# A change to a kernel

A Trainium2 kernel in Tile for eight cores. Each change is traced through the code before it is run; then its result is given, and at the end why.

## The inputs

From the reference program:

~~~python
D_MODEL = 2048
BATCH = 1
SEQ = 1024
DEPTH = 1
MIX_W = D_MODEL
ATT_W = MIX_W // 2
HEAD_DIM = 128
N_ATT_HEADS = ATT_W // HEAD_DIM
CONV_W = MIX_W // 4
CONV_TAPS = 3
POOL_W = MIX_W - ATT_W - CONV_W
POOL_WINDOWS = (2, 4, 8, 16)
POOL_GROUP = POOL_W // len(POOL_WINDOWS)
Q_BLOCK = 128
LN_EPS = 1e-5
DEEPNORM_ALPHA = (2 * DEPTH) ** 0.25
DEEPNORM_BETA = (8 * DEPTH) ** -0.25
IN_WIDTHS = (ATT_W, ATT_W, ATT_W, ATT_W, N_ATT_HEADS,
             CONV_W, CONV_W, CONV_W, CONV_W, POOL_W, POOL_W)
IN_W = sum(IN_WIDTHS)
IN_SPLITS = tuple(sum(IN_WIDTHS[:i + 1]) for i in range(len(IN_WIDTHS) - 1))
kernel_name = "hybrid_fox_shortconv_pool_deepnorm"
_drawn_inputs = setup_float32
def setup_float32(seed: int = 0) -> dict:
    key = jax.random.key(0)
    ks = jax.random.split(key, 10)
    x = jax.random.normal(ks[0], (BATCH, SEQ, D_MODEL), jnp.float32)
    w_in = jax.random.normal(ks[1], (DEPTH, D_MODEL, IN_W), jnp.float32) * D_MODEL ** -0.5
    b_f = jax.random.uniform(ks[2], (DEPTH, N_ATT_HEADS), jnp.float32, 1.0, 4.0)
    conv_w = jax.random.normal(ks[3], (DEPTH, CONV_TAPS, CONV_W), jnp.float32) * CONV_TAPS ** -0.5
    pool_w = jax.random.normal(ks[4], (DEPTH, len(POOL_WINDOWS), POOL_GROUP, POOL_GROUP),
                               jnp.float32) * POOL_GROUP ** -0.5
    pool_scale = 1.0 + 0.1 * jax.random.normal(ks[5], (DEPTH, POOL_W), jnp.float32)
    w_out = jax.random.normal(ks[6], (DEPTH, MIX_W, D_MODEL), jnp.float32) * (
        MIX_W ** -0.5 * DEEPNORM_BETA)
    ln_g = 1.0 + 0.1 * jax.random.normal(ks[7], (DEPTH, D_MODEL), jnp.float32)
    ln_b = 0.02 * jax.random.normal(ks[8], (DEPTH, D_MODEL), jnp.float32)
    return {"x": x, "w_in": w_in, "b_f": b_f, "conv_w": conv_w, "pool_w": pool_w,
            "pool_scale": pool_scale, "w_out": w_out, "ln_g": ln_g, "ln_b": ln_b}
def setup_float32(seed=0):
    import zlib
    import numpy as np
    out = dict(_drawn_inputs(seed))
    spreads = {}
    factors = {'pool_scale': 4.361, 'ln_b': 2.873}
    for name, (base, spread) in spreads.items():
        noise = np.random.default_rng([zlib.crc32(name.encode()), seed]).standard_normal(out[name].shape)
        drawn = base * np.exp(spread * noise) if base else spread * noise
        out[name] = __import__('jax').numpy.asarray(drawn.astype(out[name].dtype))
    for name, factor in factors.items():
        out[name] = (out[name] * factor).astype(out[name].dtype)
    return out
def setup_inputs():
    return {k: jnp.asarray(v).astype(jnp.bfloat16) for k, v in setup_float32(0).items()}
~~~

## The kernel

This version passes the check below.

~~~python
import numpy as np
import ml_dtypes
import concourse.bass as bass
import concourse.tile as tile
from concourse import mybir
from concourse.libnrt import (
    TRN2_NUM_CORES_PER_NODE,
    PhysicalAddress,
    get_dma_mask_from_physical,
    logical_to_physical_core_id,
)
BF = mybir.dt.bfloat16
F32 = mybir.dt.float32
ALU = mybir.AluOpType
ACTF = mybir.ActivationFunctionType
ALPHA = 2.0 ** 0.25
SCALE = 128 ** -0.5
NEG = -1.0e30
def input_shard_spec():
    return {}
def _tables():
    bf = ml_dtypes.bfloat16
    idt = np.arange(128)
    ident = np.eye(128, dtype=np.float32)
    upper = (idt[:, None] <= idt[None, :]).astype(np.float32)
    cb = np.concatenate([ident, upper, np.ones((128, 128), np.float32)], 1).astype(bf)
    mask = np.where(idt[None, :] <= idt[:, None], 0.0, NEG).astype(np.float32)
    group = (idt[:, None] % 32 == idt[None, :] % 32).astype(np.float32) * 0.25
    cf = np.concatenate([mask, group], 1).astype(np.float32)
    band = np.zeros((8, 128, 3, 128), np.float32)
    tp = idt[:, None]
    t = idt[None, :]
    for r in range(8):
        w = (2, 4, 8, 16)[r // 2]
        inw = (tp <= t) & (tp > t - w)
        band[r, :, 0] = inw / np.minimum(t + 1, w) - (tp == t)
        band[r, :, 1] = inw / float(w) - (tp == t)
        band[r, :, 2] = ((tp - 128) > t - w) / float(w)
    return cb, cf, band.reshape(8, 128, 384).astype(bf)
def kernel(tc, ins, outs):
    nc = tc.nc
    x, w_in, w_out = ins["x"], ins["w_in"], ins["w_out"]
    out = outs[0]
    cb_np, cf_np, band_np = _tables()
    cb_d = nc.inline_tensor(cb_np, name="cb_tab")
    cf_d = nc.inline_tensor(cf_np, name="cf_tab")
    band_d = nc.inline_tensor(band_np, name="band_tab")
    nc.scalar.preload_act_table_set("natural_log_exp_and_others")
    ps = nc.sync.partition_id()
    def mm(*a, **k):
        return tc.keep_in_program_order(nc.tensor.matmul(*a, **k))
    def tp(*a, **k):
        return tc.keep_in_program_order(nc.tensor.transpose(*a, **k))
    pa = nc.scalar.partition_id()
    w3 = w_in[0].rearrange("(k p) n -> p k n", p=128)
    with (
        tc.sbuf_pool(name="over", bufs=1) as ovp,
        tc.tile_pool(name="dr", bufs=1, space=bass.MemoryType.DRAM) as drp,
        tc.sbuf_pool(name="const", bufs=1) as cpool,
        tc.sbuf_pool(name="work", bufs=2) as wp,
        tc.psum_pool(name="ps", bufs=1) as pp,
    ):
        yrA = [cpool.tile([128, 8, 32], BF, name=f"yrA{p}") for p in range(4)]
        yrB = [cpool.tile([128, 8, 32], BF, name=f"yrB{p}") for p in range(4)]
        ysA = [cpool.tile([128, 8, 32], BF, name=f"ysA{p}") for p in range(4)]
        ysB = [cpool.tile([128, 8, 32], BF, name=f"ysB{p}") for p in range(4)]
        og = [drp.tile([256, 2048], BF, name=f"og{p}") for p in range(2)]
        ogs = [None, None] + [cpool.tile([128, 8, 512], BF, name=f"ogs{p}") for p in (2, 3)]
        for t in ogs[2:]:
            nc.gpsimd.memset(t[:], 0.0)
        xn = [cpool.tile([128, 16, 256], BF, name=f"xn{p}") for p in range(4)]
        osrc = [cpool.tile([128, 512], BF, name=f"osrc{p}") for p in range(4)]
        xs = [ovp.tile([128, 2048], BF, name=f"xs{b}", offset=b * 4096) for b in range(8)]
        wpu = ovp.tile([128, 16, 128], BF, name="wpu", offset=32768)
        wpuT = ovp.tile([128, 16, 128], BF, name="wpuT", offset=32768 + 4096)
        wo = [ovp.tile([128, 8, 2048], BF, name="wo0", offset=0), ovp.tile([128, 8, 2048], BF, name="wo1", offset=32768)]
        cb = cpool.tile([128, 384], BF, name="cb")
        cf = cpool.tile([128, 256], F32, name="cf")
        wnat = cpool.tile([128, 16, 385], BF, name="wnat")
        wq = cpool.tile([128, 16, 128], BF, name="wq")
        wk = cpool.tile([128, 16, 128], BF, name="wk")
        wc1 = cpool.tile([128, 16, 128], BF, name="wc1")
        wc2 = cpool.tile([128, 16, 128], BF, name="wc2")
        pw = cpool.tile([128, 64], BF, name="pw")
        psc = cpool.tile([128, 64], BF, name="psc")
        bf_t = cpool.tile([128, 1], BF, name="bf_t")
        band = cpool.tile([128, 384], BF, name="band")
        cw = cpool.tile([128, 3], BF, name="cw")
        xres = cpool.tile([128, 4, 512], BF, name="xres")
        gb = cpool.tile([128, 2, 512], BF, name="gb")
        ident, upper, ones = cb[:, 0:128], cb[:, 128:256], cb[:, 256:384]
        maskt, grp = cf[:, 0:128], cf[:, 128:256]
        def ldx(eng, b):
            eng.dma_start(out=xs[b][:], in_=x[0, b * 128:(b + 1) * 128, :])
        warm = ovp.tile([128, 512], BF, name="warm", offset=40960)
        nc.vector.memset(warm[:], 0.0)
        nc.scalar.dma_start(out=cb[:], in_=cb_d[:, :])
        ldx(nc.sync, 0)
        ldx(nc.sync, 1)
        nc.scalar.dma_start(out=wk[:], in_=w3[:, :, bass.ds(pa * 128 + 1024, 128)])
        ldx(nc.sync, 2)
        ldx(nc.sync, 3)
        nc.scalar.dma_start(out=wq[:], in_=w3[:, :, bass.ds(pa * 128, 128)])
        nc.sync.dma_start(out=wc1[:, :, 0:64], in_=w3[:, :, bass.ds(ps * 64 + 4616, 64)])
        nc.sync.dma_start(out=wc1[:, :, 64:128], in_=w3[:, :, bass.ds(ps * 64 + 4104, 64)])
        nc.sync.dma_start(out=wpu[:], in_=w3[:, :, bass.ds((ps // 2) * 128 + 6152, 128)])
        nc.sync.dma_start(out=pw[:], in_=ins["pool_w"][0, bass.ds(ps // 2, 1), :, bass.ds((ps % 2) * 64, 64)].rearrange("g c d -> (g c) d"))
        nc.sync.dma_start(out=psc[:], in_=ins["pool_scale"][0:1, bass.ds(ps * 64, 64)].broadcast_to([128, 64]))
        nc.sync.dma_start(out=wc2[:, :, 0:64], in_=w3[:, :, bass.ds(ps * 64 + 5128, 64)])
        nc.sync.dma_start(out=wc2[:, :, 64:128], in_=w3[:, :, bass.ds(ps * 64 + 5640, 64)])
        nc.sync.dma_start(out=cw[64:128, :], in_=ins["conv_w"][0, :, bass.ds(ps * 64, 64)].rearrange("j c -> c j"))
        nc.sync.dma_start(out=wnat[:, :, 0:128], in_=w3[:, :, bass.ds(ps * 128 + 2048, 128)])
        nc.sync.dma_start(out=wnat[:, :, 192:256], in_=w3[:, :, bass.ds(ps * 64 + 6664, 64)])
        nc.sync.dma_start(out=wnat[:, :, 384:385], in_=w3[:, :, bass.ds(ps + 4096, 1)])
        nc.sync.dma_start(out=wnat[:, :, 256:384], in_=w3[:, :, bass.ds(ps * 128 + 3072, 128)])
        nc.sync.dma_start(out=bf_t[:], in_=ins["b_f"][0:1, bass.ds(ps, 1)].broadcast_to([128, 1]))
        nc.sync.dma_start(out=cf[:], in_=cf_d[:, :])
        nc.sync.dma_start(out=band[:], in_=band_d[bass.ds(ps, 1), :, :].rearrange("r p c -> (r p) c"))
        for b in range(4, 8):
            ldx(nc.sync, b)
        wo_att = w_out[0, 0:1024, :].rearrange("(r p) n -> p r n", p=128)
        wo_cv = w_out[0, 1024:1536, :].rearrange("(r p) n -> p r n", p=64)
        wo_pl = w_out[0, 1536:2048, :].rearrange("(r p) n -> p r n", p=64)
        xv = x[0].rearrange("(p ri) d -> ri p d", p=4)
        qT = cpool.tile([128, 1024], BF, name="qT")
        kT = cpool.tile([128, 1024], BF, name="kT")
        nat = cpool.tile([128, 8, 192], BF, name="nat")
        ncb = cpool.tile([128, 1024], F32, name="ncb")
        uT = cpool.tile([128, 1026], BF, name="uT")
        nc.vector.memset(uT[64:128, 0:2], 0.0)
        epst = cpool.tile([128, 1], F32, name="epst")
        nc.vector.memset(epst[:], 1e-5)
        onet = cpool.tile([128, 1], F32, name="onet")
        nc.vector.memset(onet[:], 1.0)
        cwf = cpool.tile([128, 3], F32, name="cwf")
        bfn = cpool.tile([128, 1], F32, name="bfn")
        with tc.collective(
            replica_groups=[list(range(8))],
            shared_outs=[t[:] for t in yrA + yrB + og + ogs[2:]],
            sems=12,
        ) as cc:
            def tr(b):
                p, hb = b // 2, b % 2
                for h in range(2):
                    pt = pp.tile([128, 8, 128], BF, name=f"xtp{b}_{h}", tag="pp", bufs=3)
                    for k in range(8):
                        tp(pt[:, k, :], xs[b][:, (h * 8 + k) * 128:(h * 8 + k + 1) * 128], ident)
                    dst = xn[p][:, h * 8:(h + 1) * 8, hb * 128:(hb + 1) * 128]
                    if h == 0:
                        nc.vector.tensor_copy(dst, pt[:])
                    else:
                        nc.scalar.copy(dst, pt[:])
            def foldT():
                pws = cpool.tile([128, 64], BF, name="pws")
                nc.vector.tensor_mul(pws[:], pw[:], psc[:])
                for h in range(2):
                    pt = pp.tile([128, 8, 128], BF, name=f"wpt{h}", tag="pp", bufs=3)
                    for k in range(8):
                        tp(pt[:, k, :], wpu[:, h * 8 + k, :], ident)
                    if h == 0:
                        nc.vector.tensor_copy(wpuT[:, 0:8], pt[:])
                    else:
                        nc.scalar.copy(wpuT[:, 8:16], pt[:])
                return pws
            def foldM(pws):
                for h in range(2):
                    pw_ps = pp.tile([128, 8, 64], F32, name=f"pwps{h}", tag="pp", bufs=3)
                    for k in range(8):
                        mm(pw_ps[:, k, :], lhsT=wpuT[:, h * 8 + k, :], rhs=pws[:], start=True, stop=True)
                    if h == 0:
                        nc.vector.tensor_copy(wnat[:, h * 8:(h + 1) * 8, 128:192], pw_ps[:])
                    else:
                        nc.scalar.copy(wnat[:, h * 8:(h + 1) * 8, 128:192], pw_ps[:])
                nc.vector.tensor_copy(bfn[:], bf_t[:])
            def silu(dst, e, g, one):
                nc.scalar.activation(e, g, ACTF.Exp, scale=-1.0)
                nc.scalar.activation(e, e, ACTF.Ln, bias=one)
                nc.scalar.activation(e, e, ACTF.Exp, scale=-1.0)
                nc.vector.tensor_mul(dst, g, e)
            ncds, sgps, uhs, yps = {}, {}, {}, {}
            def nat_mm(b):
                p, hb = b // 2, b % 2
                acc = pp.tile([128, 512], F32, name=f"nat{b}", tag="pp", bufs=3)
                for k in range(16):
                    mm(acc[:, 0:385], lhsT=xn[p][:, k, hb * 128:hb * 128 + 128], rhs=wnat[:, k, :],
                                     start=(k == 0), stop=(k == 15))
                z = wp.tile([128, 1], F32, name="z")
                nc.vector.tensor_add(z[:], acc[:, 384:385], bfn[:])
                za = wp.tile([128, 1], F32, name="za")
                nc.vector.scalar_tensor_tensor(za[:], z[:], -1.0, z[:], ALU.mult, ALU.min)
                nc.scalar.activation(za[:], za[:], ACTF.Exp)
                nc.scalar.activation(za[:], za[:], ACTF.Ln, bias=onet[:])
                eg = wp.tile([128, 192], F32, name="eg")
                sgp = wp.tile([128, 192], BF, name="sgp", bufs=4)
                nc.scalar.copy(nat[:, b, :], acc[:, 0:192])
                silu(sgp[:], eg[:], acc[:, 192:384], onet[:])
                sgps[b] = sgp
                nl = wp.tile([128, 1], F32, name="nl")
                nc.vector.tensor_scalar(nl[:], z[:], -1.0, 0.0, ALU.mult, ALU.max)
                nc.vector.tensor_add(nl[:], nl[:], za[:])
                hi = wp.tile([128, 1], BF, name="hi")
                nc.vector.tensor_copy(hi[:], nl[:])
                hif = wp.tile([128, 1], F32, name="hif")
                nc.vector.tensor_copy(hif[:], hi[:])
                lo = wp.tile([128, 1], F32, name="lo")
                nc.vector.tensor_sub(lo[:], nl[:], hif[:])
                uh = wp.tile([128, 2, 128], BF, name="uh", bufs=3)
                nc.vector.tensor_scalar(uh[:, 0], upper, hif[:], None, ALU.mult)
                nc.vector.tensor_scalar(uh[:, 1], upper, lo[:], None, ALU.mult)
                uhs[b] = uh
            def nat_p0(b):
                uh = uhs[b]
                cps = pp.tile([128, 512], F32, name=f"cps{b}", tag="sm", bufs=2)
                mm(cps[:, 0:128], lhsT=ones, rhs=uh[:, 0], start=True, stop=False)
                mm(cps[:, 0:128], lhsT=ones, rhs=uh[:, 1], start=False, stop=True)
                sl = slice(b * 128, (b + 1) * 128)
                if b == 0:
                    nc.vector.tensor_copy(ncb[:, sl], cps[:, 0:128])
                else:
                    nc.vector.tensor_scalar(ncb[:, sl], cps[:, 0:128], ncb[:, b * 128 - 1:b * 128], None, ALU.add)
                ncd = wp.tile([128, 128], F32, name="ncd", bufs=4)
                nc.vector.tensor_add(ncd[:], ncb[:, sl], maskt)
                ncds[b] = ncd
                zp = pp.tile([128, 512], F32, name=f"zp{b}", tag="sm", bufs=2)
                bd = band[:, 0:128] if b == 0 else band[:, 128:256]
                mm(zp[:, 0:64], lhsT=bd, rhs=nat[:, b, 128:192], start=True, stop=(b == 0))
                if b > 0:
                    mm(zp[:, 0:64], lhsT=band[:, 256:384], rhs=nat[:, b - 1, 128:192], start=False, stop=True)
                yp = wp.tile([128, 64], BF, name="yp", bufs=3)
                nc.vector.tensor_mul(yp[:], zp[:, 0:64], sgps[b][:, 0:64])
                yps[b] = yp
            def nat_p1(b):
                p, hb = b // 2, b % 2
                ypt = pp.tile([128, 1024], BF, name=f"ypt{b}", tag="sm", bufs=2)
                tp(ypt[0:64, 0:128], yps[b][:], ident)
                nc.scalar.copy(ysB[p][0:64, hb * 4:hb * 4 + 4, :], ypt[0:64, 0:128].rearrange("c (s i) -> c s i", s=4))
            def tproj(p, w, name):
                acc = pp.tile([128, 512], F32, name=f"{name}{p}", tag="pp", bufs=3)
                for k in range(16):
                    mm(acc[:, 0:256], lhsT=w[:, k, :], rhs=xn[p][:, k, :], start=(k == 0), stop=(k == 15))
                return acc
            def pk(p):
                acc = tproj(p, wk, "k")
                nc.scalar.copy(kT[:, p * 256:(p + 1) * 256], acc[:, 0:256])
            def pq(p):
                acc = tproj(p, wq, "q")
                nc.scalar.mul(qT[:, p * 256:(p + 1) * 256], acc[:, 0:256], SCALE)
            c1s = {}
            def pc1(p):
                a1 = tproj(p, wc1, "c1")
                c1 = wp.tile([128, 256], F32, name="c1s", bufs=2)
                nc.scalar.copy(c1[:], a1[:, 0:256])
                if p == 0:
                    nc.vector.tensor_copy(cwf[64:128, :], cw[64:128, :])
                c1s[p] = c1
            def pc2(p):
                c1 = c1s[p]
                a2 = tproj(p, wc2, "c2")
                ec = wp.tile([128, 256], F32, name="ec", bufs=1)
                tg = wp.tile([128, 256], F32, name="tg", bufs=1)
                silu(tg[64:128], ec[64:128], a2[64:128, 0:256], onet[64:128])
                o = p * 256
                nc.vector.tensor_mul(uT[64:128, o + 2:o + 258], a2[0:64, 0:256], c1[0:64, :])
                nc.vector.tensor_mul(tg[64:128], tg[64:128], c1[64:128, :])
                yc = wp.tile([128, 256], F32, name="yc", bufs=1)
                nc.vector.tensor_scalar(yc[64:128], uT[64:128, o:o + 256], cwf[64:128, 0:1], None, ALU.mult)
                for j in (1, 2):
                    nc.vector.scalar_tensor_tensor(yc[64:128], uT[64:128, o + j:o + j + 256], cwf[64:128, j:j + 1], yc[64:128],
                                                   ALU.mult, ALU.add)
                nc.vector.tensor_mul(ysB[p][64:128, :, :], yc[64:128].rearrange("c (s i) -> c s i", s=8),
                                     tg[64:128].rearrange("c (s i) -> c s i", s=8))
            prs, rrs, pTs, yas = {}, {}, {}, {}
            def a1(b):
                nk = (b + 1) * 128
                s_ps = pp.tile([128, 1024], F32, name=f"s{b}", tag="s", bufs=1)
                for c0 in range(0, nk, 512):
                    c1 = min(nk, c0 + 512)
                    mm(s_ps[:, c0:c1], lhsT=qT[:, b * 128:(b + 1) * 128], rhs=kT[:, c0:c1], start=True, stop=True)
                s_sb = wp.tile([128, 1024], F32, name="ssb")
                mx = wp.tile([128, 2], F32, name="mx")
                if b > 0:
                    nc.vector.tensor_tensor_reduce(s_sb[:, 0:b * 128], s_ps[:, 0:b * 128], ncb[:, 0:b * 128], 1.0, NEG,
                                                   ALU.add, ALU.max, mx[:, 0:1])
                nc.vector.tensor_tensor_reduce(s_sb[:, b * 128:nk], s_ps[:, b * 128:nk], ncds[b][:], 1.0,
                                               mx[:, 0:1] if b > 0 else NEG, ALU.add, ALU.max, mx[:, 1:2])
                nm = wp.tile([128, 1], F32, name="nm")
                nc.vector.tensor_scalar(nm[:], mx[:, 1:2], -1.0, None, ALU.mult)
                pr = wp.tile([128, 1024], BF, name="pr")
                rs = wp.tile([128, 1], F32, name="rs")
                nc.scalar.activation(pr[:, 0:nk], s_sb[:, 0:nk], ACTF.Exp, bias=nm[:], accum_out=rs[:])
                rr = wp.tile([128, 1], F32, name="rr", bufs=3)
                nc.vector.reciprocal(rr[:], rs[:])
                prs[b], rrs[b] = pr, rr
            def a2(b):
                pr = prs[b]
                pT = wp.tile([128, 8, 128], BF, name="pT")
                t_ps = pp.tile([128, 8, 128], BF, name=f"pt{b}", tag="pt", bufs=1)
                for j in range(b + 1):
                    tp(t_ps[:, j, :], pr[:, j * 128:(j + 1) * 128], ident)
                n0 = (2 * b + 4) // 3
                nc.vector.tensor_copy(pT[:, 0:n0], t_ps[:, 0:n0])
                if n0 <= b:
                    nc.scalar.copy(pT[:, n0:b + 1], t_ps[:, n0:b + 1])
                pTs[b] = pT
            def a3(b):
                pT = pTs[b]
                yv = pp.tile([128, 512], F32, name=f"yv{b}", tag="sm", bufs=2)
                for j in range(b + 1):
                    mm(yv[:, 0:128], lhsT=pT[:, j, :], rhs=nat[:, j, 0:128], start=(j == 0), stop=(j == b))
                ya = wp.tile([128, 128], BF, name="ya")
                nc.vector.scalar_tensor_tensor(ya[:], yv[:, 0:128], rrs[b][:], sgps[b][:, 64:192], ALU.mult, ALU.mult)
                yas[b] = ya
            def a4(b):
                p, hb = b // 2, b % 2
                yat = pp.tile([128, 1024], BF, name=f"yat{b}", tag="sm", bufs=2)
                tp(yat[:, 0:128], yas[b][:], ident)
                nc.scalar.copy(ysA[p][:, hb * 4:hb * 4 + 4, :], yat[:, 0:128].rearrange("c (s i) -> c s i", s=4))
            incs = {}
            def send(dst, src, slot):
                incs[slot] = cc.remote_dma_broadcast_einops(dst[:], src[:], remote_sem=cc.sems[slot], rearrange="R p S c -> S p R c")
            def sB(p):
                send(yrB[p], ysB[p], 4 + p)
            def sA(p):
                send(yrA[p], ysA[p], p)
            accs = {}
            def opm(p, a):
                yr = (yrA, yrB)[a][p]
                slot = a * 4 + p
                cc.wait_inc(cc.sems[slot], incs[slot], acquire=[yr[:]])
                if a == 1:
                    accs[p] = pp.tile([128, 512], F32, name=f"op{p}", tag="pp", bufs=3)
                acc = accs[p]
                for r in range(8):
                    for j in range(4):
                        mm(acc[j * 32:(j + 1) * 32, :], lhsT=yr[:, r, :],
                                         rhs=wo[a][:, r, j * 512:(j + 1) * 512],
                                         start=(a == 1 and r == 0), stop=(a == 0 and r == 7), tile_position=(0, j * 32))
            mvs = {}
            def lna(p):
                acc = accs[p]
                zt = wp.tile([128, 512], F32, name="zt")
                nc.vector.scalar_tensor_tensor(zt[:], xres[:, p, :], ALPHA, acc[:], ALU.mult, ALU.add)
                st = wp.tile([128, 6], F32, name="st")
                nc.vector.bn_stats(st[:], zt[:])
                mv = wp.tile([128, 3], F32, name="mv")
                nc.vector.bn_aggr(mv[:, 0:2], st[:])
                nc.vector.tensor_mul(mv[:, 2:3], mv[:, 0:1], mv[:, 0:1])
                mvs[p] = (zt, mv)
            def lnb(p):
                zt, mv = mvs[p]
                gp = pp.tile([128, 512], F32, name=f"gp{p}", tag="sm", bufs=2)
                mm(gp[:, 0:3], lhsT=grp, rhs=mv[:], start=True, stop=True)
                gs = wp.tile([128, 4], F32, name="gs")
                nc.vector.tensor_copy(gs[:, 0:3], gp[:, 0:3])
                nc.vector.tensor_add(gs[:, 1:2], gs[:, 1:2], gs[:, 2:3])
                nc.vector.tensor_mul(gs[:, 3:4], gs[:, 0:1], gs[:, 0:1])
                nc.vector.tensor_sub(gs[:, 1:2], gs[:, 1:2], gs[:, 3:4])
                rstd = wp.tile([128, 1], F32, name="rstd")
                nc.scalar.activation(rstd[:], gs[:, 1:2], ACTF.Ln, bias=epst[:])
                nc.scalar.activation(rstd[:], rstd[:], ACTF.Exp, scale=-0.5)
                nc.vector.scalar_tensor_tensor(zt[:], zt[:], gs[:, 0:1], gb[:, 0, :], ALU.subtract, ALU.mult)
                nc.vector.scalar_tensor_tensor(osrc[p][:], zt[:], rstd[:], gb[:, 1, :], ALU.mult, ALU.add)
                if p == 0:
                    gather(0)
            def gather(p):
                if p < 2:
                    incs[8 + p] = cc.remote_dma_broadcast_einops(og[p][:], osrc[p][:], remote_sem=cc.sems[8 + p],
                                                         repeat="R (j i) c -> S (R i) (j c)", sizes=dict(j=4))
                    return
                for arm in tc.SwitchCoreId([mybir.EngineType.Pool], n=2 * TRN2_NUM_CORES_PER_NODE):
                    first = arm.logical - arm.logical % 8
                    chip = [logical_to_physical_core_id(first + r, arm.node_id_4, trn_type="TRN2") for r in range(8)]
                    root = PhysicalAddress.from_phys(chip[0])
                    rank = arm.logical % 8
                    cc.remote_dma(ogs[p][:, rank, :], osrc[p][:], remote_sem=cc.sems[8 + p], pid=root.pnc, routing_id=root.rid,
                                  dma_engine_mask=get_dma_mask_from_physical(chip[rank], chip[0]))
                    if rank == 0:
                        n = sum(bin(get_dma_mask_from_physical(c, chip[0])).count("1") for c in chip)
                        cc.wait_inc(cc.sems[8 + p], n, acquire=[ogs[p][:]])
            def store(p):
                dst = og[p][:] if p < 2 else ogs[p][:]
                if p < 2:
                    cc.wait_inc(cc.sems[8 + p], incs[8 + p], acquire=[dst])
                if p < 2:
                    nc.sync.dma_start(out=out[0, p * 256:(p + 1) * 256, :], in_=dst)
                else:
                    for j in range(4):
                        (nc.sync, nc.scalar)[j % 2].dma_start(
                            out=out[0, p * 256:(p + 1) * 256, j * 512:(j + 1) * 512].rearrange("(r i) c -> i r c", i=32),
                            in_=ogs[p][j * 32:(j + 1) * 32])
            def late_loads():
                for j in range(4):
                    nc.sync.dma_start(out=xres[j * 32:(j + 1) * 32], in_=xv[bass.ds(ps * 32, 32), :, j * 512:(j + 1) * 512])
                    nc.sync.dma_start(out=gb[j * 32:(j + 1) * 32, 0, :], in_=ins["ln_g"][0:1, j * 512:(j + 1) * 512].broadcast_to([32, 512]))
                    nc.sync.dma_start(out=gb[j * 32:(j + 1) * 32, 1, :], in_=ins["ln_b"][0:1, j * 512:(j + 1) * 512].broadcast_to([32, 512]))
                for q in range(4):
                    sl = slice(q * 2, q * 2 + 2)
                    nc.sync.dma_start(out=wo[1][0:64, sl], in_=wo_pl[:, sl])
                    nc.sync.dma_start(out=wo[1][64:128, sl], in_=wo_cv[:, sl])
                for q in range(4):
                    sl = slice(q * 2, q * 2 + 2)
                    nc.sync.dma_start(out=wo[0][:, sl], in_=wo_att[:, sl])
            wps = pp.tile([128, 512], F32, name="wps", tag="pp", bufs=3)
            for _ in range(14):
                mm(wps[:], lhsT=warm[:, 0:128], rhs=warm[:], start=True, stop=True)
            tr(0); tr(1); pk(0); tr(2); tr(3); pk(1); pq(0); pq(1)
            pc1(0); pws = foldT(); pc1(1); pc2(0); foldM(pws); pc2(1)
            nat_mm(0); nat_mm(1); nat_p0(0); a1(0); tr(4); nat_mm(2)
            nat_p0(1); nat_p1(0); a1(1); a2(0); tr(5); nat_mm(3)
            nat_p0(2); nat_p1(1); a3(0); a2(1); a1(2)
            late_loads()
            pk(2); a4(0); sB(0); a3(1); nat_p0(3); nat_p1(2); a2(2)
            tr(6); a4(1); sA(0); a1(3); nat_p1(3); sB(1); a3(2)
            tr(7)
            pq(2); a4(2); a2(3)
            nat_mm(4); a3(3)
            nat_mm(5); a4(3); sA(1); nat_p0(4); a1(4)
            pc1(2); nat_p0(5); nat_p1(4); a2(4); a1(5)
            pc2(2); nat_p1(5); a3(4); a2(5); sB(2)
            pk(3); a4(4); a3(5)
            pq(3); a4(5); sA(2)
            opm(0, 1); opm(0, 0); lna(0)
            nat_mm(6); lnb(0); store(0); nat_mm(7); nat_p0(6); a1(6)
            opm(1, 1); nat_p0(7); nat_p1(6); a2(6); a1(7)
            opm(1, 0); nat_p1(7); a3(6); lna(1)
            pc1(3); a2(7); a4(6)
            pc2(3); a3(7); sB(3); lnb(1)
            opm(2, 1); a4(7); sA(3); gather(1); store(1)
            opm(2, 0); lna(2)
            opm(3, 1); lnb(2); opm(3, 0)
            gather(2)
            store(2)
            lna(3); lnb(3)
            gather(3)
            store(3)
~~~

## The check

Each version is built for the chip and then run in the instruction-level simulator with its race detector on. The run must end, and the outputs must be finite and agree with the reference within bounds. A version can fail by a data race, a semaphore race, a deadlock, NaN or inf, wrong values, a read of memory that it has not written, or a refusal by the build. The simulator fills memory that was never written with NaN and refuses most reads of bytes that still belong to an earlier tile. Tile gives a tile its slot at its first write; tiles of one tag take their slots in the order in which the code first writes them, while other ready work may be reordered; a deadlock over slots is found when the kernel is built.

## Change 1, to the kernel above

~~~diff
--- before.py
+++ after.py
@@ -51,11 +51,10 @@
         return tc.keep_in_program_order(nc.tensor.matmul(*a, **k))
     def tp(*a, **k):
         return tc.keep_in_program_order(nc.tensor.transpose(*a, **k))
-    pa = nc.scalar.partition_id()
     w3 = w_in[0].rearrange("(k p) n -> p k n", p=128)
     with (
         tc.sbuf_pool(name="over", bufs=1) as ovp,
-        tc.tile_pool(name="dr", bufs=1, space=bass.MemoryType.DRAM) as drp,
+        tc.sbuf_pool(name="over2", bufs=1) as xp2,
         tc.sbuf_pool(name="const", bufs=1) as cpool,
         tc.sbuf_pool(name="work", bufs=2) as wp,
         tc.psum_pool(name="ps", bufs=1) as pp,
@@ -64,23 +63,22 @@
         yrB = [cpool.tile([128, 8, 32], BF, name=f"yrB{p}") for p in range(4)]
         ysA = [cpool.tile([128, 8, 32], BF, name=f"ysA{p}") for p in range(4)]
         ysB = [cpool.tile([128, 8, 32], BF, name=f"ysB{p}") for p in range(4)]
-        og = [drp.tile([256, 2048], BF, name=f"og{p}") for p in range(2)]
-        ogs = [None, None] + [cpool.tile([128, 8, 512], BF, name=f"ogs{p}") for p in (2, 3)]
-        for t in ogs[2:]:
-            nc.gpsimd.memset(t[:], 0.0)
-        xn = [cpool.tile([128, 16, 256], BF, name=f"xn{p}") for p in range(4)]
+        xn = [xp2.tile([128, 16, 256], BF, name=f"xn{p}", offset=p * 8192) for p in range(2)]
+        xg = cpool.tile([128, 8, 8, 128], BF, name="xg")
+        xsrc = cpool.tile([128, 8, 128], BF, name="xsrc")
         osrc = [cpool.tile([128, 512], BF, name=f"osrc{p}") for p in range(4)]
-        xs = [ovp.tile([128, 2048], BF, name=f"xs{b}", offset=b * 4096) for b in range(8)]
+        xs = [ovp.tile([128, 2048], BF, name=f"xs{b}", offset=b * 4096) for b in range(4)]
+        xs_own = ovp.tile([128, 1024], BF, name="xs_own", offset=16384)
         wpu = ovp.tile([128, 16, 128], BF, name="wpu", offset=32768)
         wpuT = ovp.tile([128, 16, 128], BF, name="wpuT", offset=32768 + 4096)
         wo = [ovp.tile([128, 8, 2048], BF, name="wo0", offset=0), ovp.tile([128, 8, 2048], BF, name="wo1", offset=32768)]
         cb = cpool.tile([128, 384], BF, name="cb")
         cf = cpool.tile([128, 256], F32, name="cf")
         wnat = cpool.tile([128, 16, 385], BF, name="wnat")
-        wq = cpool.tile([128, 16, 128], BF, name="wq")
-        wk = cpool.tile([128, 16, 128], BF, name="wk")
-        wc1 = cpool.tile([128, 16, 128], BF, name="wc1")
-        wc2 = cpool.tile([128, 16, 128], BF, name="wc2")
+        wq = xp2.tile([128, 16, 128], BF, name="wq", offset=20480)
+        wk = xp2.tile([128, 16, 128], BF, name="wk", offset=16384)
+        wc1 = xp2.tile([128, 16, 128], BF, name="wc1", offset=24576)
+        wc2 = xp2.tile([128, 16, 128], BF, name="wc2", offset=28672)
         pw = cpool.tile([128, 64], BF, name="pw")
         psc = cpool.tile([128, 64], BF, name="psc")
         bf_t = cpool.tile([128, 1], BF, name="bf_t")
@@ -97,10 +95,11 @@
         nc.scalar.dma_start(out=cb[:], in_=cb_d[:, :])
         ldx(nc.sync, 0)
         ldx(nc.sync, 1)
-        nc.scalar.dma_start(out=wk[:], in_=w3[:, :, bass.ds(pa * 128 + 1024, 128)])
+        nc.sync.dma_start(out=wk[:], in_=w3[:, :, bass.ds(ps * 128 + 1024, 128)])
         ldx(nc.sync, 2)
         ldx(nc.sync, 3)
-        nc.scalar.dma_start(out=wq[:], in_=w3[:, :, bass.ds(pa * 128, 128)])
+        nc.sync.dma_start(out=xs_own[:], in_=x[0, bass.ds((ps // 2) * 128 + 512, 128), bass.ds((ps % 2) * 1024, 1024)])
+        nc.sync.dma_start(out=wq[:], in_=w3[:, :, bass.ds(ps * 128, 128)])
         nc.sync.dma_start(out=wc1[:, :, 0:64], in_=w3[:, :, bass.ds(ps * 64 + 4616, 64)])
         nc.sync.dma_start(out=wc1[:, :, 64:128], in_=w3[:, :, bass.ds(ps * 64 + 4104, 64)])
         nc.sync.dma_start(out=wpu[:], in_=w3[:, :, bass.ds((ps // 2) * 128 + 6152, 128)])
@@ -116,8 +115,6 @@
         nc.sync.dma_start(out=bf_t[:], in_=ins["b_f"][0:1, bass.ds(ps, 1)].broadcast_to([128, 1]))
         nc.sync.dma_start(out=cf[:], in_=cf_d[:, :])
         nc.sync.dma_start(out=band[:], in_=band_d[bass.ds(ps, 1), :, :].rearrange("r p c -> (r p) c"))
-        for b in range(4, 8):
-            ldx(nc.sync, b)
         wo_att = w_out[0, 0:1024, :].rearrange("(r p) n -> p r n", p=128)
         wo_cv = w_out[0, 1024:1536, :].rearrange("(r p) n -> p r n", p=64)
         wo_pl = w_out[0, 1536:2048, :].rearrange("(r p) n -> p r n", p=64)
@@ -136,9 +133,26 @@
         bfn = cpool.tile([128, 1], F32, name="bfn")
         with tc.collective(
             replica_groups=[list(range(8))],
-            shared_outs=[t[:] for t in yrA + yrB + og + ogs[2:]],
-            sems=12,
+            shared_outs=[t[:] for t in yrA[:3] + yrB[:3]] + [xg[:]],
+            sems=7,
         ) as cc:
+            def xl(b, k):
+                if b < 4:
+                    return xn[b // 2][:, k, (b % 2) * 128:(b % 2) * 128 + 128]
+                return xg[:, 2 * (b - 4) + k // 8, k % 8, :]
+            def xr(p, k):
+                if p < 2:
+                    return xn[p][:, k, :]
+                return xg[:].rearrange("c (p b h) k i -> c p h k b i", p=2, b=2)[:, p - 2, k // 8, k % 8]
+            def trx():
+                pt = pp.tile([128, 8, 128], BF, name="xtown", tag="pp", bufs=3)
+                for k in range(8):
+                    tp(pt[:, k, :], xs_own[:, k * 128:(k + 1) * 128], ident)
+                nc.vector.tensor_copy(xsrc[:, 0:4], pt[:, 0:4])
+                nc.scalar.copy(xsrc[:, 4:8], pt[:, 4:8])
+                inc = cc.remote_dma_broadcast_einops(xg[:].rearrange("c r k i -> c r (k i)"), xsrc[:].rearrange("c k i -> c (k i)"),
+                                                     remote_sem=cc.sems[6], repeat="R p c -> S p R c")
+                cc.wait_inc(cc.sems[6], inc, acquire=[xg[:]])
             def tr(b):
                 p, hb = b // 2, b % 2
                 for h in range(2):
@@ -182,7 +196,7 @@
                 p, hb = b // 2, b % 2
                 acc = pp.tile([128, 512], F32, name=f"nat{b}", tag="pp", bufs=3)
                 for k in range(16):
-                    mm(acc[:, 0:385], lhsT=xn[p][:, k, hb * 128:hb * 128 + 128], rhs=wnat[:, k, :],
+                    mm(acc[:, 0:385], lhsT=xl(b, k), rhs=wnat[:, k, :],
                                      start=(k == 0), stop=(k == 15))
                 z = wp.tile([128, 1], F32, name="z")
                 nc.vector.tensor_add(z[:], acc[:, 384:385], bfn[:])
@@ -237,7 +251,7 @@
             def tproj(p, w, name):
                 acc = pp.tile([128, 512], F32, name=f"{name}{p}", tag="pp", bufs=3)
                 for k in range(16):
-                    mm(acc[:, 0:256], lhsT=w[:, k, :], rhs=xn[p][:, k, :], start=(k == 0), stop=(k == 15))
+                    mm(acc[:, 0:256], lhsT=w[:, k, :], rhs=xr(p, k), start=(k == 0), stop=(k == 15))
                 return acc
             def pk(p):
                 acc = tproj(p, wk, "k")
@@ -315,18 +329,16 @@
                 yat = pp.tile([128, 1024], BF, name=f"yat{b}", tag="sm", bufs=2)
                 tp(yat[:, 0:128], yas[b][:], ident)
                 nc.scalar.copy(ysA[p][:, hb * 4:hb * 4 + 4, :], yat[:, 0:128].rearrange("c (s i) -> c s i", s=4))
-            incs = {}
             def send(dst, src, slot):
-                incs[slot] = cc.remote_dma_broadcast_einops(dst[:], src[:], remote_sem=cc.sems[slot], rearrange="R p S c -> S p R c")
+                inc = cc.remote_dma_broadcast_einops(dst[:], src[:], remote_sem=cc.sems[slot], rearrange="R p S c -> S p R c")
+                cc.wait_inc(cc.sems[slot], inc, acquire=[dst[:]])
             def sB(p):
-                send(yrB[p], ysB[p], 4 + p)
+                send(yrB[p], ysB[p], (p % 3) * 2 + 1)
             def sA(p):
-                send(yrA[p], ysA[p], p)
+                send(yrA[p], ysA[p], (p % 3) * 2)
             accs = {}
             def opm(p, a):
                 yr = (yrA, yrB)[a][p]
-                slot = a * 4 + p
-                cc.wait_inc(cc.sems[slot], incs[slot], acquire=[yr[:]])
                 if a == 1:
                     accs[p] = pp.tile([128, 512], F32, name=f"op{p}", tag="pp", bufs=3)
                 acc = accs[p]
@@ -360,34 +372,22 @@
                 nc.scalar.activation(rstd[:], rstd[:], ACTF.Exp, scale=-0.5)
                 nc.vector.scalar_tensor_tensor(zt[:], zt[:], gs[:, 0:1], gb[:, 0, :], ALU.subtract, ALU.mult)
                 nc.vector.scalar_tensor_tensor(osrc[p][:], zt[:], rstd[:], gb[:, 1, :], ALU.mult, ALU.add)
-                if p == 0:
-                    gather(0)
             def gather(p):
-                if p < 2:
-                    incs[8 + p] = cc.remote_dma_broadcast_einops(og[p][:], osrc[p][:], remote_sem=cc.sems[8 + p],
-                                                         repeat="R (j i) c -> S (R i) (j c)", sizes=dict(j=4))
-                    return
                 for arm in tc.SwitchCoreId([mybir.EngineType.Pool], n=2 * TRN2_NUM_CORES_PER_NODE):
                     first = arm.logical - arm.logical % 8
                     chip = [logical_to_physical_core_id(first + r, arm.node_id_4, trn_type="TRN2") for r in range(8)]
                     root = PhysicalAddress.from_phys(chip[0])
                     rank = arm.logical % 8
-                    cc.remote_dma(ogs[p][:, rank, :], osrc[p][:], remote_sem=cc.sems[8 + p], pid=root.pnc, routing_id=root.rid,
+                    cc.remote_dma(ogs[p][:, rank, :], osrc[p][:], remote_sem=cc.sems[2 + p], pid=root.pnc, routing_id=root.rid,
                                   dma_engine_mask=get_dma_mask_from_physical(chip[rank], chip[0]))
                     if rank == 0:
                         n = sum(bin(get_dma_mask_from_physical(c, chip[0])).count("1") for c in chip)
-                        cc.wait_inc(cc.sems[8 + p], n, acquire=[ogs[p][:]])
+                        cc.wait_inc(cc.sems[2 + p], n, acquire=[ogs[p][:]])
             def store(p):
-                dst = og[p][:] if p < 2 else ogs[p][:]
-                if p < 2:
-                    cc.wait_inc(cc.sems[8 + p], incs[8 + p], acquire=[dst])
-                if p < 2:
-                    nc.sync.dma_start(out=out[0, p * 256:(p + 1) * 256, :], in_=dst)
-                else:
-                    for j in range(4):
-                        (nc.sync, nc.scalar)[j % 2].dma_start(
-                            out=out[0, p * 256:(p + 1) * 256, j * 512:(j + 1) * 512].rearrange("(r i) c -> i r c", i=32),
-                            in_=ogs[p][j * 32:(j + 1) * 32])
+                for j in range(4):
+                    (nc.sync if p < 3 else (nc.sync, nc.scalar)[j % 2]).dma_start(
+                        out=out[0, p * 256:(p + 1) * 256, j * 512:(j + 1) * 512].rearrange("(r i) c -> i r c", i=32),
+                        in_=ogs[p][j * 32:(j + 1) * 32])
             def late_loads():
                 for j in range(4):
                     nc.sync.dma_start(out=xres[j * 32:(j + 1) * 32], in_=xv[bass.ds(ps * 32, 32), :, j * 512:(j + 1) * 512])
@@ -403,33 +403,37 @@
             wps = pp.tile([128, 512], F32, name="wps", tag="pp", bufs=3)
             for _ in range(14):
                 mm(wps[:], lhsT=warm[:, 0:128], rhs=warm[:], start=True, stop=True)
-            tr(0); tr(1); pk(0); tr(2); tr(3); pk(1); pq(0); pq(1)
+            tr(0); tr(1); pk(0); tr(2); tr(3); pk(1); trx(); pq(0); pq(1)
             pc1(0); pws = foldT(); pc1(1); pc2(0); foldM(pws); pc2(1)
-            nat_mm(0); nat_mm(1); nat_p0(0); a1(0); tr(4); nat_mm(2)
-            nat_p0(1); nat_p1(0); a1(1); a2(0); tr(5); nat_mm(3)
+            late_loads()
+            pk(2); pq(2)
+            nat_mm(0); nat_mm(1); nat_p0(0); a1(0); nat_mm(2)
+            nat_p0(1); nat_p1(0); a1(1); a2(0); nat_mm(3)
             nat_p0(2); nat_p1(1); a3(0); a2(1); a1(2)
-            late_loads()
-            pk(2); a4(0); sB(0); a3(1); nat_p0(3); nat_p1(2); a2(2)
-            tr(6); a4(1); sA(0); a1(3); nat_p1(3); sB(1); a3(2)
-            tr(7)
-            pq(2); a4(2); a2(3)
+            pc1(2); a4(0); sB(0); a3(1); nat_p0(3); nat_p1(2); a2(2)
+            pc2(2); a4(1); sA(0); a1(3); nat_p1(3); sB(1); a3(2)
+            pk(3); a4(2); a2(3)
             nat_mm(4); a3(3)
             nat_mm(5); a4(3); sA(1); nat_p0(4); a1(4)
-            pc1(2); nat_p0(5); nat_p1(4); a2(4); a1(5)
-            pc2(2); nat_p1(5); a3(4); a2(5); sB(2)
-            pk(3); a4(4); a3(5)
-            pq(3); a4(5); sA(2)
+            pq(3); nat_p0(5); nat_p1(4); a2(4); a1(5)
+            pc1(3); nat_p1(5); a3(4); a2(5); sB(2)
+            pc2(3); a4(4); a3(5)
+            nat_mm(6); a4(5); sA(2)
+        ogs = [xp2.tile([128, 8, 512], BF, name=f"ogs{p}", offset=p * 8192) for p in range(4)]
+        with tc.collective(
+            replica_groups=[list(range(8))],
+            shared_outs=[yrA[3][:], yrB[3][:]] + [t[:] for t in ogs],
+            sems=6,
+        ) as cc:
             opm(0, 1); opm(0, 0); lna(0)
-            nat_mm(6); lnb(0); store(0); nat_mm(7); nat_p0(6); a1(6)
+            nat_mm(7); lnb(0); gather(0); store(0); nat_p0(6); a1(6)
             opm(1, 1); nat_p0(7); nat_p1(6); a2(6); a1(7)
-            opm(1, 0); nat_p1(7); a3(6); lna(1)
-            pc1(3); a2(7); a4(6)
-            pc2(3); a3(7); sB(3); lnb(1)
-            opm(2, 1); a4(7); sA(3); gather(1); store(1)
-            opm(2, 0); lna(2)
+            opm(1, 0); nat_p1(7); sB(3); a3(6); lna(1); a2(7); a4(6)
+            opm(2, 1); lnb(1); a3(7)
+            opm(2, 0); a4(7); sA(3); lna(2)
+            gather(1); store(1)
             opm(3, 1); lnb(2); opm(3, 0)
-            gather(2)
-            store(2)
+            gather(2); store(2)
             lna(3); lnb(3)
             gather(3)
             store(3)
~~~

### Trace

1. The diff, hunk by hunk.
- Header: `pa` and DRAM pool `drp` go; `xp2` (SBUF, offset-placed) arrives.
- Tiles: `og`, both `ogs` in `cpool` and their `nc.gpsimd.memset` go; `xn[0..1]` sit at `xp2` 0 and 8192; `xg` [128,8,8,128], `xsrc`, `xs_own` are new; `xs` keeps four blocks; `wk`, `wq`, `wc1`, `wc2` move to `xp2` 16384 to 32767.
- Loads: `wk`, `wq` go to the sync queue; `xs_own` is loaded; `ldx` 4 to 7 go.
- Collective 1: shared `yrA[:3]`, `yrB[:3]`, `xg`; 7 semaphores; helpers `xl`, `xr`, `trx`.
- `nat_mm`, `tproj`: operands through `xl`, `xr`.
- `send` waits at once; slots become `(p % 3) * 2` (+1); `opm` loses its wait.
- `gather`, `store`: one path for all p, semaphores `2 + p`; `lnb` no longer calls `gather(0)`.
- Schedule: reordered; collective 2 with `ogs` at `xp2` offsets `p * 8192`, 6 semaphores.

2. Space. Removed from `cpool`: xn 32768, ogs 16384, four weights 16384, together 65536 bytes per partition. Added: `xp2` 32768, `xg` 8·8·128·2 = 16384, `xsrc` 2048, together 51200. The total falls by 14336. PSUM tags and bufs are unchanged. Space closes.

3. Does the x exchange have the right indices? Core r loads rows `(ps // 2) * 128 + 512` and columns `(ps % 2) * 1024`. Core 0: block 4, left half; core 3: block 5, right half; core 7: block 7, right half. `trx` makes `xsrc[c,k,i]` = x[row i, half·1024 + k·128 + c], and `"R p c -> S p R c"` puts core R's data in `xg[:, R]`. `xl(4,0)` reads R=0, k=0; `xl(5,9)` reads R=3, k=1; `xl(7,15)` reads R=7, k=7. All agree.

4. `xr` splits R as (p b h): R = 4(p-2) + 2b + h. For p=2, k=9: h=1, k=1, so R=1 and R=3, blocks 4 and 5. For p=3, k=15: R=5 and R=7. The operand is [128, 2, 128], 256 columns against `acc[:, 0:256]`. Dim 0 is the partition and the later steps stay inside the row of 8192 elements, which is what the Trainium skill's SBUF page asks. Whether the builder wants equal ranks of the two free shapes is not printed; the count is equal.

5. Who writes `xg` before `pk(2)`? `cc.wait_inc(cc.sems[6], inc, acquire=[xg[:]])` comes in `trx`, after all eight cores' broadcasts, and `pk(2)` is later in the code. Can the cores block one another? The data of a core's send needs only `xs_own`, `ident` and two copies; none of it comes from another core. No cycle.

6. Semaphores, collective 1. `sB(0)` slot 1, `sA(0)` 0, `sB(1)` 3, `sA(1)` 2, `sB(2)` 5, `sA(2)` 4, `trx` 6: seven slots, each met once. Collective 2: `sB(3)` 3 % 3 = 0, slot 1; `sA(3)` slot 0; `gather` slots 2, 3, 4, 5. Six, each once. `opm(0..2)` lies after waits in collective 1; `opm(3, 1)` and `opm(3, 0)` come after `sB(3)` and `sA(3)`. How a second `tc.collective` hands out its semaphores is not printed.

7. Order of waits across cores in collective 2: `gather(0)`, `sB(3)`, `sA(3)`, `gather(1)`, `gather(2)`, `gather(3)`. Rank 0 waits in `gather(0)` for the eight `osrc[0]`, which need `opm(0, ·)` and `lnb(0)`. These need data of collective 1 only. `sB(3)` needs `nat_p1(6)`, `nat_p1(7)` and `pc2(3)`, none waiting on a gather. No cycle.

8. PSUM tag `pp`, three slots. In the order of the code, `op0` is read by `lna(0)` before `nat7` is written; `op1` is freed by `lna(1)`, `op2` by `lna(2)`, `op3` is last. In that order at most two live accumulators overlap. `xtown` is freed by its two copies. No slot cycle.

9. The early `late_loads`: `wo[0]` covers 0 to 32767, over `xs[0..3]` and `xs_own` (16384 to 18431); `wo[1]` covers `wpu`, `wpuT`, `warm`. The readers `tr(0..3)`, `trx`, `foldT`, `foldM` and the warming matmuls all come earlier in the code, so Tile makes the loads wait for their release. `wo` is fully written by its loads before `opm`.

10. `ogs` over `xp2`: `ogs[0]` is over `xn[0]`, `ogs[1]` over `xn[1]`, `ogs[2]` over `wk` and `wq`, `ogs[3]` over `wc1` and `wc2`. Could a remote write hit a still-read tile? Last readers are `nat_mm(1)` and `nat_mm(3)` for xn, `pk(3)`, `pq(3)`, `pc1(3)`, `pc2(3)` for the weights, all before collective 2. `nat_mm(7)` reads `xg`, elsewhere. The `ogs` are among `shared_outs`, so readiness is for the collective to signal. This suspicion finds no fault.

11. Who writes `ogs[p]` on each core, under that name? The arm runs `cc.remote_dma(ogs[p][:, rank, :], osrc[p][:], ..., pid=root.pnc, ...)`, whose destination is `chip[0]`. For ranks 0 to 7 the eight slices [:, 0..7, :] land on rank 0. No core writes `ogs` of ranks 1 to 7.

12. Who reads it? `store(p)` stands outside the switch: `in_=ogs[p][j * 32:(j + 1) * 32]` for j = 0..3 on every core. On rank 0 `cc.wait_inc(cc.sems[2 + p], n, acquire=[ogs[p][:]])` precedes it. On rank 1 the read of `ogs[0]` meets bytes last written by `tr(0)` and `tr(1)` as `xn[0]`; of `ogs[3]`, by loads of `wc1` and `wc2`.

13. Did anything cover this earlier? The passing kernel had `for t in ogs[2:]: nc.gpsimd.memset(t[:], 0.0)`, a write under the tile's name on all cores, and for p < 2 the broadcast filled `og` on all cores. Both were removed, and no line writes the new `ogs` on ranks 1 to 7. The bytes are not NaN, since old tiles filled them, so a NaN test alone would not stop it. The check states that it refuses most reads of bytes that still belong to an earlier tile. `shared_outs` and a wait in rank 0's arm put no data there. Whether entering the collective re-labels the bytes is not printed; re-labelled bytes would be unwritten ones of `ogs`.

14. Remaining places: `store` shapes are [32, 8, 512] on both sides for each j; `gather(0)` follows `lnb(0)` explicitly, so `osrc[0]` is written; dynamic slices in `xs_own` reach row 1023 and column 2047, inside the tensor.

15. Weighing. The exchange of x, the semaphores, tags and space close. What remains is the read in `store(0)` on ranks 1 to 7, met on every schedule: the bytes of `ogs[0]` hold `xn[0]` there, with no write under the new name. The doubt lies in how the collective treats a shared tile that receives nothing. The forecast is a refused read of another tile's bytes, first at `store(0)`.

Verdict before the run: it reads memory that it has not written, or goes out of bounds (chance of passing: 35 in 100).

### Result

The version read memory that it had not written, or went out of bounds.

~~~text
concourse.bass_interp.WorkerFailure: Worker process crashed during simulation: 2 (exit code 1), 5 (exit code 1), 6 (exit code 1), 8 (exit code 1)
Worker 2 raised RuntimeError: Attempt to read data for sbuf tensor ogs0_1283 (id: 203) accessed memory that's potentially conflicting with
- xn0_128 (line 66, id: 22)
(The other workers' errors are in this exception's `raised`, and on stderr.)
~~~

## Trying a fix

Steps 11 to 13 found this fault. The message's read of `ogs0_1283` is `store(0)`, and its conflicting owner `xn0_128` is the `xn[0]` tile at `xp2` offset 0. A repair has to write all four `ogs` on every core, before their remote writes.

~~~diff
--- before.py
+++ after.py
@@ -421,4 +421,6 @@
             nat_mm(6); a4(5); sA(2)
         ogs = [xp2.tile([128, 8, 512], BF, name=f"ogs{p}", offset=p * 8192) for p in range(4)]
+        for t in ogs:
+            nc.gpsimd.memset(t[:], 0.0)
         with tc.collective(
             replica_groups=[list(range(8))],
~~~

Each `ogs` tile gets a full write under its own name on all cores, after the last use of `xn[0..1]` and the four weights, whose readers all stand earlier. The second collective opens later, as in the passing kernel, so rank 0's slices should land after the zeros. No space or semaphore is added. The risk is a fault in the second collective that the crash hid, or a Pool ordering problem; both look smaller than the evidence for the fix. Chance of passing: 82 in 100.

The patched version passed the check.

The run confirms that writing all four `ogs` on every core removes the refused read; the patched version was not run on a chip. The patch cures the fault. It gives ranks 1 to 7 zeros to read, not results: what they store to their own `out` is still not the output, and only rank 0 receives the slices. On rank 0 the remote writes into `ogs` must now follow the memsets. "A repair has to write" is stricter than the rule: confining `store` to rank 0 would also remove the reads on the other ranks. "As in the passing kernel" is false of a second collective; that kernel has one.

## Why change 1 failed

The rule is the check's: most reads of bytes that still belong to an earlier tile are refused, this one among them. A write on one core gives the same tile on another core no data, and `cc.wait_inc` under `if rank == 0:` fills nothing.

Before the change, `nc.gpsimd.memset(t[:], 0.0)` wrote `ogs[2:]` and the broadcast filled `og`, both on every core.

On a chip the read would return old `xn` bytes, which those cores would store to their own `out`; whether those outputs are used is not printed.

The trace in hindsight. The forecast was right, for the right cause. Steps 11 to 13 decided it.

False in step 7: "Rank 0 waits in `gather(0)` for the eight `osrc[0]`". `cc.wait_inc` runs nothing by default; rank 0's later accesses to `ogs[0]` wait. Step 1's "`send` waits at once" is false in the same way: `send` only announces the count at once, and the later uses of `dst` wait for it.

Step 5 leaned on the same idea harmlessly, since `pk(2)` reads the acquired `xg`. Step 13's doubt about re-labelled bytes is settled: the message still names the `xn[0]` tile as owner. The unprinted points of steps 4 and 6 stopped nothing here, as the patched version passed with those lines unchanged.

To carry over. When a gather to one core replaces a broadcast, or a clearing memset is removed, check core by core who writes the destination before each read left outside the receiving core's arm, above all where it reuses an older tile's offset.
